# A change to a kernel

A Trainium2 kernel in Tile. Each change is traced through the code before it is run; then its result is given, and at the end why.

## The inputs

From the reference program:

~~~python
D_MODEL = 1024
BATCH = 1
SEQ = 256
DEPTH = 2
GRID_W = 64
CTX_LEN = 256
EPS = 1e-6
ROPE_THETA = 10000.0
Q_BLOCK = 128
LRU_WIDTH = 512
LRU_BLOCKS = 8
LRU_BLOCK = LRU_WIDTH // LRU_BLOCKS
CONV_W = 4
LRU_C = 8.0
MLA_HEADS = 8
MLA_Q_RANK = 256
MLA_KV_RANK = 128
MLA_NOPE = 64
MLA_ROPE = 32
MLA_V = 64
MLA_SCALE = (MLA_NOPE + MLA_ROPE) ** -0.5
GQA_HEADS = 8
GQA_KV_HEADS = 2
GQA_GROUP = GQA_HEADS // GQA_KV_HEADS
GQA_DIM = 64
GQA_SCALE = GQA_DIM ** -0.5
N_BRANCH = 3
BRANCH_W = 512
N_GROUPS = 4
EXPERTS_PER_GROUP = 8
N_EXPERTS = N_GROUPS * EXPERTS_PER_GROUP
TOP_K = 2
D_EXPERT = 256
KV_SIZES = (LRU_WIDTH, MLA_KV_RANK, MLA_ROPE, GQA_KV_HEADS * GQA_DIM, GQA_KV_HEADS * GQA_DIM)
Q_SIZES = (LRU_WIDTH, MLA_Q_RANK, GQA_HEADS * GQA_DIM, N_BRANCH * D_MODEL)
KV_SIDE = LRU_WIDTH + MLA_KV_RANK + MLA_ROPE + 2 * GQA_KV_HEADS * GQA_DIM
D_IN = KV_SIDE + LRU_WIDTH + MLA_Q_RANK + GQA_HEADS * GQA_DIM + N_BRANCH * D_MODEL
~~~

The reference program's inputs, by name, type and shape:

~~~text
x: float32 [1, 256, 1024]
c: float32 [1, 1024]
ctx: float32 [1, 256, 1024]
c_ctx: float32 [1024]
w_mod: float32 [2, 1024, 6144]
b_mod: float32 [2, 6144]
g_mix: float32 [2, 1024]
g_ffn: float32 [2, 1024]
w_in: float32 [2, 1024, 5280]
conv_w: float32 [2, 4, 512]
conv_b: float32 [2, 512]
lru_wa: float32 [2, 2, 8, 64, 64]
lru_ba: float32 [2, 2, 512]
lru_wi: float32 [2, 2, 8, 64, 64]
lru_bi: float32 [2, 2, 512]
lru_lambda: float32 [2, 2, 512]
mla_gq: float32 [2, 256]
mla_wuq: float32 [2, 256, 768]
mla_gkv: float32 [2, 128]
mla_wukv: float32 [2, 128, 1024]
gqa_gq: float32 [2, 64]
gqa_gk: float32 [2, 64]
w_branch: float32 [2, 3, 512, 1024]
w_out: float32 [2, 1024, 1024]
moe_wg: float32 [2, 1024, 4]
moe_bg: float32 [2, 4]
moe_we: float32 [2, 1024, 32]
moe_be: float32 [2, 32]
moe_w1: float32 [2, 32, 1024, 256]
moe_w3: float32 [2, 32, 1024, 256]
moe_w2: float32 [2, 32, 256, 1024]
g_final: float32 [1024]
~~~

## The kernel

This version passes the check below. Parts that the changes do not touch are left out, as marked.

~~~python
import math
import numpy as np
import concourse.bass as bass
import concourse.tile as tile
from concourse import mybir
F32 = mybir.dt.float32
F32R = mybir.dt.float32r
BF16 = mybir.dt.bfloat16
I32 = mybir.dt.int32
AF = mybir.ActivationFunctionType
ALU = mybir.AluOpType
AX = mybir.AxisListType.X
PSUM = bass.MemoryType.PSUM
D, SEQ, CTX, DEPTH = 1024, 256, 256, 2
EPS = 1e-6
CAP = 64
NE = 32
W_BLOCKS = [(0, 256), (256, 256), (512, 160), (672, 256), (928, 256), (1184, 256),
            (1440, 256), (1696, 256), (1952, 256)] + [(2208 + 256 * i, 256) for i in range(12)]
W_OFF = {}
_o = 0
for _c, _n in W_BLOCKS:
    W_OFF[_c] = (_o, _n)
    _o += 8 * _n
CI, CPM, CPG, CON, COH, CTR, CRT, CIO, CSL = 0, 128, 256, 384, 416, 448, 576, 1600, 1856
NC = 1872 + 32
SGM, SGF, SCW, SCB, SBA, SBI, SLM, SGQ, SGKV, SHQ, SHK, SBM, SBR, SWR = (
    0, 8, 16, 32, 36, 44, 52, 60, 62, 63, 64, 65, 113, 114)
NS = 114 + 8 * 36
class Net:
    def __init__(self, tc, ap, dbg=None):
        self.tc, self.nc, self.ap, self.dbg = tc, tc.nc, ap, dbg or {}
        self.fallback, self.nw, self.na = True, 3, (19, 20)
        self.wcnt = self.nx = 0
        self.nb1 = 16
    def ps(self, tag, shape=(128, 512), dt=F32, name=None):
        return self.pp.tile(list(shape), dt, tag=tag, name=name or "ps_" + tag)
    def tiny(self, shape, dt=F32, name="ty"):
        return self.ty.tile(list(shape), dt, name=name)
    def tiny1(self, shape, dt=F32, name="ty"):
        return self.ty1.tile(list(shape), dt, name=name)
    def dump(self, name, ap):
        if name in self.dbg:
            self.nc.sync.dma_start(self.dbg[name], ap)
    def mark(self, name, ins):
        if hasattr(self, "marks"):
            self.marks.append((name, ins.ins.name))
    def dumpi(self, name, i, ap):
        if name in self.dbg:
            self.nc.sync.dma_start(self.dbg[name][:, i, :], ap)
    def wblock(self, src, shape):
        n = self.wcnt % (self.nw + self.nx)
        self.wcnt += 1
        if n < self.nw:
            t = self.wp.tile([128, 2048], F32, tag="w", name="wblk")
        else:
            t = self.mo.tile([128, 2048], F32, tag="wx", name="wblk", bufs=self.nx)
        n = int(np.prod(shape))
        v = t[:, :n]
        if len(shape) == 2:
            v = v.rearrange("p (a b) -> p a b", b=shape[1])
        elif len(shape) == 3:
            v = v.rearrange("p (a b c) -> p a b c", b=shape[1], c=shape[2])
        if src is not None:
            self.nc.sync.dma_start(v, src)
        return v
    def win(self, l, c):
        off, n = W_OFF[c]
        return self.wblock(self.ap["w_in"][l, :, off:off + 8 * n].rearrange("p (k c) -> p k c", c=n), (8, n))
    def rsqrt(self, out, ms, shape):
        v = self.nc.vector
        y, t = out, self.tiny(shape, name="nt")
        v.tensor_scalar(y.bitcast(I32), ms.bitcast(I32), -0.5, 1597463007.0, op0=ALU.mult, op1=ALU.add)
        for _ in range(3):
            v.tensor_tensor(t, y, y, op=ALU.mult)
            v.scalar_tensor_tensor(t, t, -0.5, ms, op0=ALU.mult, op1=ALU.mult)
            v.scalar_tensor_tensor(y, t, 1.5, y, op0=ALU.add, op1=ALU.mult)
    def bcast_rows(self, ps, cols):
        for t, c in enumerate(cols):
            self.nc.tensor.transpose(ps[:, 128 * t:128 * t + 128], c, self.ident)
    def stat(self, p, j, off, T):
        sq = self.sqp.tile([128, 512], F32, tag="sq", name="sq")
        self.nc.scalar.activation(sq[:, :T], self.xT[:, j, off:off + T], AF.Square)
        q = j % 4
        self.nc.tensor.matmul(p[32 * q:32 * q + 32, :T], self.ones32, sq[:, :T], start=j < 4, stop=j >= 4)
    def rows(self):
        return self.sqp.tile([128, 512], F32, tag="rows", name="rows")
    def rstd(self, p, T, rows=None):
        nc, TT = self.nc, T // 128
        if rows is None:
            rows = self.rows()
            nc.vector.tensor_copy(rows[:, :T], p[:, :T])
        pc = self.ps("t", (128, 4, 128))
        for t in range(TT):
            nc.tensor.transpose(pc[:, t, :], rows[:, 128 * t:128 * t + 128], self.ident)
        ss = self.tiny([128, TT], name="ss")
        nc.vector.reduce_sum(ss, pc[:, :TT, :].rearrange("p t (c r) -> p t c r", r=32)[:, :, :, 0], axis=AX)
        ms = self.tiny([128, TT], name="ms")
        nc.vector.tensor_scalar(ms, ss, 1.0 / D, EPS, op0=ALU.mult, op1=ALU.add)
        r = self.tiny([128, TT], name="rs")
        self.rsqrt(r, ms, [128, TT])
        return r
    def rstd_b(self, r, T):
        pb = self.ps("m")
        self.bcast_rows(pb, [r[:, t:t + 1].to_broadcast([128, 128]) for t in range(T // 128)])
        return pb
    def norm(self, pb, off, T, G, SH, j, out):
        nc = self.nc
        for s in range(T // 256):
            r = 1 - s if T == 512 else 0
            c = slice(256 * s, 256 * s + 256)
            nc.vector.scalar_tensor_tensor(out[:, c], self.xT[:, j, off:off + T][:, c], G[:, j, r:r + 1], pb[:, c],
                                           op0=ALU.mult, op1=ALU.mult)
            nc.scalar.activation(out[:, c], out[:, c], AF.Identity, bias=SH[:, j, r:r + 1])
    def norm_split(self, pb, G, SH, j, hi, lo):
        nc = self.nc
        t = self.sqp.tile([128, 512], F32, tag="sq", name="hf")
        for s in range(2):
            c, sh = slice(256 * s, 256 * s + 256), SH[:, j, 1 - s:2 - s]
            nc.vector.scalar_tensor_tensor(t[:, c], self.xT[:, j, c], G[:, j, 1 - s:2 - s], pb[:, c],
                                           op0=ALU.mult, op1=ALU.mult)
            if j % 2:
                nc.scalar.activation(hi[:, c], t[:, c], AF.Identity, bias=sh)
                nc.vector.scalar_tensor_tensor(lo[:, c], t[:, c], sh, hi[:, c].bitcast(F32),
                                               op0=ALU.add, op1=ALU.subtract)
            else:
                nc.scalar.activation(t[:, c], t[:, c], AF.Identity, bias=sh)
        if j % 2 == 0:
            self.split(t, hi, lo, nc.gpsimd)
    def split(self, src, hi, lo, eng=None):
        self.nc.scalar.activation(hi, src, AF.Copy)
        if eng is None:
            self.nc.vector.tensor_tensor(lo, src, hi.bitcast(F32), op=ALU.subtract)
        else:
            self.gtt(lo, src, hi.bitcast(F32), ALU.subtract)
    def gtt(self, out, a, b, op):
        self.nc.gpsimd.tensor_tensor(out, a, b, op=op)
    def gcopy(self, out, a):
        self.nc.gpsimd.tensor_scalar(out, a, 1.0, None, op0=ALU.mult)
    def wsplit(self, w, c0, nk, m=128, eng=None):
        parts = []
        for k0 in range(0, nk, 4):
            t = self.mx.tile([128, 2, 4, 128], F32R, tag="sp", name="spl")
            hi, lo = t[:, 0, :, :m], t[:, 1, :, :m]
            self.split(w[:, k0:k0 + 4, c0:c0 + m], hi, lo, eng)
            parts += [(hi[:, k], lo[:, k]) for k in range(4)]
        return parts
    def dense(self, p, w, x, cs, first=True, last=True, mark=None):
        nk = len(x)
        for k in range(nk):
            (hi, lo), (xh, xl) = w[k], x[k]
            i = self.nc.tensor.matmul(p, hi, xh[:, cs], start=first and k == 0, stop=False)
            if k == 0 and mark:
                self.mark(mark, i)
            self.nc.tensor.matmul(p, hi, xl[:, cs], start=False, stop=False)
            self.nc.tensor.matmul(p, lo, xh[:, cs], start=False, stop=last and k == nk - 1)
    def gr(self, tag, name, dt=F32, shape=(128, 512)):
        return self.mx.tile(list(shape), dt, tag=tag, name=name)
    def gl(self, tag, name, dt=F32):
        return self.mx.tile([128, self.Tq], dt, tag="b" if tag == "a" and self.Tq == 256 else tag, name=name)
    def mod_steps(self, l, b):
        st = {}
        def step(k):
            if k == 0:
                st["p"] = self.ps("d")
            p = st["p"]
            w = self.wblock(self.ap["w_mod"][l, 128 * k:128 * k + 128, 2048 * b:2048 * b + 2048], (2048,))
            for c in range(4):
                self.nc.tensor.matmul(p[32 * c:32 * c + 32, :], self.csil[:, k, :], w[:, 512 * c:512 * c + 512],
                                      start=k == 0, stop=k == 7)
            if k == 7:
                self.mod_end(l, b, p)
        return [lambda k=k: step(k) for k in range(8)]
    def mod_first(self, l):
        nc, st = self.nc, {}
        def step(h, k2):
# ... lines 177 to 180 left out
            if place == "w":
                w = self.wblock(None, (2, 2, 512))
            elif place == "t":
                w = self.gr("lt", "wm", F32, (128, 4, 512)).rearrange("p (a b) c -> p a b c", b=2)
            else:
                w = None
            c0 = 512 * h
            if w is None:
                ws = [[self.gr("z", "wm") for _ in range(2)] for _ in range(2)]
                for i in range(2):
# ... lines 191 to 204 left out
            if k2 < 3:
                return
            v = nc.vector
            m = self.sqp.tile([128, 512], F32, tag="rows", name="mrow")
            v.tensor_copy(m[:, :256], p[:, :256])
            pt = self.ps("t", (128, 4, 128))
            for j in range(2):
                nc.tensor.transpose(pt[:, j, :], m[:, 128 * j:128 * j + 128], self.ident)
            M, sm = self.modT[l], self.small[l]
            dst = M[:, 0:16, :].rearrange("p (s h c j) r -> p h s c j r", h=2, c=2, j=2)[:, h]
            src = pt[:, 0:2].rearrange("p j (s c q) -> p s c j q", s=2, c=2)
            bm = sm[:, SBM:SBM + 16].rearrange("p (s h c j) -> p h s c j", h=2, c=2, j=2)[:, h]
            for i in range(2):
# ... lines 218 to 221 left out
    def mod_end(self, l, b, p):
        nc = self.nc
        m = self.sqp.tile([128, 512], F32, tag="rows", name="mrow")
        nc.vector.tensor_copy(m, p)
        pt = self.ps("t", (128, 4, 128))
        for j in range(4):
            nc.tensor.transpose(pt[:, j, :], m[:, 128 * j:128 * j + 128], self.ident)
        bm = self.small[l][:, SBM + 16 * b:SBM + 16 * b + 16].rearrange("p (c j) -> p c j", j=4)
        src = pt.rearrange("p j (c q) -> p c j q", q=32)
        dst = self.modT[l][:, 16 * b:16 * b + 16, :].rearrange("p (c j) r -> p c j r", j=4)
        for r in range(2):
            nc.vector.tensor_tensor(dst[:, :, :, r], src[:, :, :, r], bm, op=ALU.add)
        M, sm = self.modT[l], self.small[l]
        if b == 0:
            self.gain(M[:, 8:16, :], sm[:, SGM:SGM + 8])
        elif b == 1:
            nc.vector.tensor_scalar(M[:, 16:24, :], M[:, 16:24, :], 0.5, None, op0=ALU.mult)
        else:
            self.gain(M[:, 32:40, :], sm[:, SGF:SGF + 8])
            self.router_cols(l)
    def router_cols(self, l):
        nc, v = self.nc, self.nc.vector
        M, sm = self.modT[l], self.small[l]
        wr = sm[:, SWR:SWR + 288].rearrange("p (k c) -> p k c", c=36)
        for r in range(2 if l == 0 else 1):
            v.tensor_tensor(self.wrg[l][:, r], wr, M[:, 32:40, r:r + 1].to_broadcast([128, 8, 36]), op=ALU.mult)
        p = self.ps("t")
        for k in range(8):
# ... lines 250 to 253 left out
        for r in range(2):
            nc.tensor.transpose(p[:, r, :36], bc[:36, r:r + 1].to_broadcast([36, 128]), self.ident[:36, :36])
        v.tensor_copy(self.rrow[l], p[:, :, :36])
    def gain(self, sc, g):
        for r in range(2):
            self.nc.vector.scalar_tensor_tensor(sc[:, :, r], sc[:, :, r], 1.0, g, op0=ALU.add, op1=ALU.mult)
    def proj(self, tag, w, c0, m, cs, hT, mark=None, xs=None):
        p = self.ps(tag)
        self.dense(p[:m, cs], self.wsplit(w, c0, 8, m), hT, xs or cs, mark=mark)
        return p
    def mixer(self, l, pb):
        nc, tc = self.nc, self.tc
        v, s, g = nc.vector, nc.scalar, nc.gpsimd
        sm, M = self.small[l], self.modT[l]
        full = l == 0
        lo, Tq = (0, 512) if full else (256, 256)
        self.Tq = Tq
        L, A, Z = slice(lo, 512), slice(0, 512), slice(0, Tq)
# ... lines 272 to 282 left out
        def xsplit(kh, i):
            return self.wsplit(w[i // 2][:, 4 * kh:4 * kh + 4], 128 * (i % 2), 4)
        xw = [xsplit(0, i) for i in range(3)]
        hT = []
        for j in range(8):
            hi, lw = self.gr("h", "hTh", F32R), self.gr("h", "hTl", F32R)
            self.norm_split(pb, M[:, 8:16, :], M[:, 0:8, :], j, hi, lw)
            hT.append((hi, lw))
        mods = self.mod_steps(0, 1) + self.mod_steps(0, 2) if full else self.mod_steps(1, 2)
        def domods(n):
            for _ in range(min(n, len(mods))):
                mods.pop(0)()
        bd = []
        for i in range(4):
            t = self.mx.tile([128, 4, 128], F32, tag="z" if full else "a", name="bd")
# ... lines 298 to 319 left out
        wuq = self.mx.tile([128, 2, 768], F32, tag="wuq", name="wuq")
        nc.sync.dma_start(wuq, ap["mla_wuq"][l].rearrange("(k p) c -> p k c", p=128))
        wukv = self.mx.tile([128, 1024], F32, tag="wukv", name="wukv")
# ... lines 323 to 325 left out
        def lru(i2):
            A_, G_ = {}, {}
            T = self.gr("lt", "lt", F32, (128, 4, 512))
# ... lines 329 to 362 left out
        def sq_of(p, cs):
            q = self.sqp.tile([128, 512], F32, tag="sq", name="sqn")
            s.activation(q[:, cs], p[:, cs], AF.Square)
            return q
        def tok_major(rows, parts):
            pc = self.ps("t", (128, 4, 128))
            for t in range(4):
                n = parts(t)
                if n:
                    nc.tensor.transpose(pc[:, t, :n], rows[:n, 128 * t:128 * t + 128], self.ident[:n, :n])
            return pc
        def rope_in(x, n, perm, cs, sn, eng):
            pr = self.ps("m")
            nc.tensor.matmul(pr[:n, :256], perm[:n, :n], x[:n], start=True, stop=True)
            a = self.sqp.tile([128, 512], F32, tag="sq", name="ra")
            v.tensor_tensor(a[:n, :256], pr[:n, :256], sn[:n], op=ALU.mult)
            if eng is v:
                v.tensor_tensor(x[:n], x[:n], cs[:n], op=ALU.mult)
            else:
                self.gtt(x[:n], x[:n], cs[:n], ALU.mult)
            v.tensor_tensor(x[:n], x[:n], a[:n, :256], op=ALU.add)
# ... lines 384 to 390 left out
        rows = self.sqp.tile([128, 512], F32, tag="rows", name="rows")
# ... lines 392 to 408 left out
        ms = self.tiny([128, 4, 2], name="mms")
# ... lines 410 to 414 left out
        pb = self.ps("m")
        self.bcast_rows(pb, [mrs[:, t, 0:1].to_broadcast([128, 128]) for t in range(4)])
        v.tensor_tensor(ckv, ckv, pb, op=ALU.mult)
        self.dump(f"ckv{l}", ckv)
        domods(0 if full else 2)
        gel = []
        def gates(i2):
            w = self.win(l, 928 + 256 * i2)
            for i in (2 * i2, 2 * i2 + 1):
                p = self.proj("acc", w, 128 * (i % 2), 128, L, hT)
                a, x = self.gl("z", "ga"), self.gl("gt", "gx")
                s.activation(x, p[:, L], AF.Copy)
                s.activation(a, p[:, L], AF.Square, scale=0.044715 ** 0.5)
                v.scalar_tensor_tensor(a, a, 1.0, x, op0=ALU.add, op1=ALU.mult)
                s.activation(a, a, AF.Tanh, scale=0.7978845608028654)
                v.scalar_tensor_tensor(a, a, 1.0, x, op0=ALU.add, op1=ALU.mult)
                gel.append(a)
# ... lines 432 to 447 left out
        def merge(b, j, y):
# ... lines 449 to 462 left out
            v.scalar_tensor_tensor(gt, gt, 1.0, pp[:, L], op0=ALU.add, op1=ALU.mult)
            self.gtt(zT[j], zT[j], gt, ALU.add)
            if b == 2:
                hi, lw = self.gl("a", "zh", F32R), self.gl("a", "zl", F32R)
                self.split(zT[j], hi, lw)
                zs[j] = (hi, lw)
        def softmax(pS, n, rs):
            nb = self.tiny([128, 1], name="nb")
            v.reduce_max(nb, pS[:, :n], axis=AX, negate=True)
            v.tensor_tensor(nb, nb, rs, op=ALU.mult)
            P = self.gr("a", "P")
            sm_ = self.tiny([128, 1], name="sm")
            s.activation(P[:, :n], pS[:, :n], AF.Exp, bias=nb, scale=rs, accum_out=sm_)
            r = self.tiny([128, 1], name="r")
            v.reciprocal(r, sm_)
            v.tensor_scalar(P[:, :n], P[:, :n], r, None, op0=ALU.mult)
            return P
        def attend(qk, vcols, po, rs):
            for st in range(t0 // 2, 2):
                nk = 256 * (st + 1)
                Ps = [[], []]
                for hh in range(2):
                    for qt in range(2):
                        pS = self.ps("s")
                        a = 256 * st + 128 * qt - lo
                        n = len(qk[hh])
                        for m, (q_, k_) in enumerate(qk[hh]):
                            nc.tensor.matmul(pS[:, :nk], q_[:, a:a + 128], k_[:, :nk], start=m == 0, stop=m == n - 1)
                        Ps[hh].append(softmax(pS, nk, rs(2 * st + qt, hh)))
                for c2 in range(nk // 256):
                    PT = []
                    for hh in range(2):
                        pt = self.ps("t", (128, 2, 256))
                        for cc in range(2):
                            for qt in range(2):
                                c = 2 * c2 + cc
                                nc.tensor.transpose(pt[:, cc, 128 * qt:128 * qt + 128],
                                                    Ps[hh][qt][:, 128 * c:128 * c + 128], self.ident)
                        t_ = self.gr("a", "PT", F32, (128, 2, 256))
                        s.activation(t_, pt, AF.Copy)
                        PT.append(t_)
                    for cc in range(2):
# ... lines 505 to 508 left out
        def y_split(ys):
            out = []
            for i in range(4):
                hi, lw = self.gl("y", "yh", F32R), self.gl("y", "yl", F32R)
                self.split(ys[:, i], hi, lw)
                out.append((hi, lw))
            return out
        steps = [(0, j) for j in range(8)]
        def fill(y, n):
            for _ in range(n):
                b, j = steps.pop(0)
                merge(b, j, y)
                domods(-(-len(mods) // (24 - 8 * b - j)))
        if full:
            self.mods1 = self.mod_steps(1, 1)
            mods += self.mod_steps(1, 0) + self.mods1[:0]
        y1 = self.gr("lt", "y1", F32, (128, 4, Tq))
        KTs = [[self.gr("a", "KT") for _ in range(2)] for _ in range(2)]
        for k in KTs[0] + KTs[1]:
            self.gcopy(k[64:96, :], kr[:32, :])
        for i in range(4):
# ... lines 530 to 536 left out
            V = self.gr("a", "V", F32, (128, 4, 128))
            p = self.ps("m", (128, 4, 128))
            for t in range(4):
                nc.tensor.matmul(p[:, t, :], ckv[:, 128 * t:128 * t + 128], wukv[:, 512 + 128 * i:640 + 128 * i],
                                 start=True, stop=True)
            s.activation(V, p, AF.Copy)
            QT = [self.gl("a", "QT") for _ in range(2)]
            KT = KTs[i % 2]
# ... lines 545 to 547 left out
            for hh in range(2):
                s.activation(QT[hh][0:64], p[64 * hh:64 * hh + 64, L], AF.Copy)
                h4 = (2 * i + hh) % 4
                self.gcopy(QT[hh][64:96], qr[32 * h4:32 * h4 + 32])
            p2 = self.ps("m")
            nc.tensor.matmul(p2, wukv[:, 128 * i:128 * i + 128], ckv, start=True, stop=True)
            for hh in range(2):
                v.tensor_copy(KT[hh][0:64, :], p2[64 * hh:64 * hh + 64, :])
# ... lines 556 to 566 left out
        pa = self.ps("m")
        nc.tensor.matmul(pa[0:32, :], self.onesh, q, start=True, stop=True)
        rows = self.sqp.tile([128, 512], F32, tag="rows", name="rows")
        v.tensor_copy(rows[:32, :], pa[:32, :])
        pc = tok_major(rows, lambda t: 32)
        ms = self.tiny([128, 4, 2], name="kms")
        v.tensor_scalar(ms, pc[:, :, 0:2], 1.0 / 64, EPS, op0=ALU.mult, op1=ALU.add)
        krs = self.tiny([128, 4, 2], name="krs")
        self.rsqrt(krs, ms, [128, 4, 2])
        rope_in(gk[:, 256:], 128, self.permG, self.cosG, self.sinG, v)
        p = self.proj("acc", w, 128, 128, A, hT)
        gvT = self.gr("a", "gvT")
        s.activation(gvT, p, AF.Copy)
        pb = self.ps("m")
        for t in range(4):
            for hh in range(2):
                nc.tensor.matmul(pb[64 * hh:64 * hh + 64, 128 * t:128 * t + 128],
                                 krs[:, t, hh:hh + 1].to_broadcast([128, 64]), self.ident, start=True, stop=True)
        v.tensor_tensor(gk, gk, pb, op=ALU.mult)
        kh, kl = [[self.gr("a", "gk" + n, F32R) for _ in range(2)] for n in "hl"]
        for kv in range(2):
            r, o = slice(64 * kv, 64 * kv + 64), slice(64 - 64 * kv, 128 - 64 * kv)
            self.split(gk[r], kh[kv][r], kl[kv][r])
            s.activation(kh[kv][o], gk[r], AF.Copy)
            self.gcopy(kl[kv][o], kl[kv][r].bitcast(F32))
        gq = []
        pa = self.ps("m")
        for i in range(4):
# ... lines 595 to 599 left out
            s.activation(x, p[:, L], AF.Identity, scale=self.gqs[l][:, 2:3])
            nc.tensor.matmul(pa[32 * i:32 * i + 32, L], self.onesh, q[:, L], start=True, stop=True)
            gq.append(x)
        rows = self.sqp.tile([128, 512], F32, tag="rows", name="rows")
        v.tensor_copy(rows[:, L], pa[:, L])
        pc = tok_major(rows, lambda t: 128 if t >= t0 else 0)
        ms = self.tiny([128, 4, 8], name="qms")
        v.tensor_scalar(ms[:, t0:].rearrange("p t (c r) -> p t c r", r=2),
                        pc[:, t0:, :].rearrange("p t (c r) -> p t c r", r=32)[:, :, :, 0:2],
                        1.0 / 64, EPS, op0=ALU.mult, op1=ALU.add)
        qrs = self.tiny([128, 4, 8], name="qrs")
        self.rsqrt(qrs[:, t0:], ms[:, t0:], [128, 4 - t0, 8])
        pv_ = self.ps("t", (128, 4, 128))
        for t in range(4):
            nc.tensor.transpose(pv_[:, t, :], gvT[:, 128 * t:128 * t + 128], self.ident)
        gv = self.gr("a", "gv", F32, (128, 4, 128))
        s.activation(gv, pv_, AF.Copy)
        for i in range(4):
            rope_in(gq[i][:, Tq - 256:], 128, self.permG, self.cosG, self.sinG, g)
        steps += [(1, j) for j in range(8)]
        y2 = self.gr("lt", "y2", F32, (128, 4, Tq))
        for i in range(4):
            po = self.ps("o")
            kv = i // 2
            qk = []
            for hh in range(2):
                q = self.gl("a", "qs", F32R)
                r, o = slice(64 * hh, 64 * hh + 64), slice(64 - 64 * hh, 128 - 64 * hh)
                self.split(gq[i][r], q[r], q[o])
                qk.append([(q, kh[kv]), (q[r], kl[kv][r])])
            attend(qk, lambda c, hh: gv[:, c, 64 * kv:64 * kv + 64], po, lambda t, hh: qrs[:, t, 2 * i + hh:2 * i + hh + 1])
            v.tensor_copy(y2[:, i], po[:, L])
            fill(y1, 2)
        y2 = y_split(y2)
        steps += [(2, j) for j in range(8)]
        fill(y2, 8)
        domods(99)
        T2 = 512 if l == 0 else 256
        x2 = 512 - T2
        pst, prt = self.ps("m"), self.ps("o")
        def tail(j):
            self.stat(pst, j, x2, T2)
            for r in range(T2 // 256):
                nc.tensor.matmul(prt[:36, 256 * r:256 * r + 256], self.wrg[l][:, 1 - r if T2 == 512 else 0, j, :],
                                 self.xT[:, j, x2 + 256 * r:x2 + 256 * r + 256], start=j + r == 0, stop=j == 7,
                                 skip_group_check=True)
        for j in range(8):
            if j % 2 == 0:
                w = self.wblock(ap["w_out"][l, :, 2048 * (j // 2):2048 * (j // 2) + 2048]
                                .rearrange("p (k c) -> p k c", c=256), (8, 256))
            p = self.proj("acc", w, 128 * (j % 2), 128, L, zs, f"wo{j}", Z)
            self.residual(j, p, lo, Tq, lo, M[:, 16:24, :])
            if j:
                tail(j - 1)
        tail(7)
        return pst, prt
    def residual(self, j, p, plo, T, xlo, G):
        for s in range(T // 256):
            x = self.xT[:, j, xlo + 256 * s:xlo + 256 * s + 256]
            r = 1 if xlo + 256 * s < 256 else 0
            self.nc.vector.scalar_tensor_tensor(x, p[:, plo + 256 * s:plo + 256 * s + 256], G[:, j, r:r + 1], x,
                                                op0=ALU.mult, op1=ALU.add)
    def route(self, l, p, rs, T):
        nc = self.nc
        v, s, g = nc.vector, nc.scalar, nc.gpsimd
        TT = T // 128
        lt = self.sqp.tile([128, 512], F32, tag="rows", name="lgT")
        s.activation(lt[:36, :T], p[:36, :T], AF.Copy)
        pt = self.ps("t", (128, 4, 128))
        for t in range(TT):
            nc.tensor.transpose(pt[:, t, :36], lt[:36, 128 * t:128 * t + 128], self.ident[:36, :36])
        Lg = self.tiny1([128, TT, 36], name="Lg")
        for t in range(TT):
            r = (1 if t < 2 else 0) if T == 512 else 0
            v.scalar_tensor_tensor(Lg[:, t, :], pt[:, t, :36], rs[:, t:t + 1], self.rrow[l][:, r, :],
                                   op0=ALU.mult, op1=ALU.add)
        gl, el = Lg[:, :, 0:4], Lg[:, :, 4:36]
        def b(x, n):
            return x[:, :, None].to_broadcast([128, TT, n])
        def io(n):
            return self.iota[:, None, :n].to_broadcast([128, TT, n])
        def first(eq, n, nm):
            cand = self.tiny1([128, TT, n], name=nm + "c")
            v.scalar_tensor_tensor(cand, eq, -64.0, io(n), op0=ALU.mult, op1=ALU.add)
            i = self.tiny1([128, TT], name=nm + "i")
            v.tensor_reduce(i, cand, axis=AX, op=ALU.min)
            oh = self.tiny1([128, TT, n], name=nm + "o")
            v.tensor_tensor(oh, cand, b(i, n), op=ALU.is_equal)
            return i, oh
        gm = self.tiny1([128, TT], name="gm")
        v.reduce_max(gm, gl, axis=AX)
        gd = self.tiny1([128, TT, 4], name="gd")
        v.tensor_tensor(gd, gl, b(gm, 4), op=ALU.subtract)
        ge = self.tiny1([128, TT, 4], name="ge")
        s.activation(ge, gd, AF.Exp)
# ... lines 695 to 719 left out
        kp = self.mo.tile([128, 4, TT], F32, tag="kp", name="kp")
# ... lines 721 to 727 left out
        ek = self.mo.tile([128, 2, TT], F32, tag="ek", name="ek")
        for k, i in enumerate((i1, i2)):
            v.scalar_tensor_tensor(ek[:, k, :], gi, 8.0, i, op0=ALU.mult, op1=ALU.add)
        v.tensor_scalar(ek, ek, 576.0, None, op0=ALU.add)
# ... lines 732 to 742 left out
        rk = self.mo.tile([128, 2, TT], F32, tag="rk", name="rk")
# ... lines 744 to 749 left out
        mci = self.mo.tile([128, 1], I32, tag="mci", name="mci")
        v.tensor_scalar(mci, mc, -0.498, None, op0=ALU.add)
        return kp, ek, rk, mci
    def keys(self, kp, ek, rk, T):
        nc, TT = self.nc, T // 128
        v = nc.vector
        a = self.tiny([128, 2, TT], name="ka")
        v.tensor_scalar(a, rk, 0.0, -1e6, op0=ALU.is_lt, op1=ALU.mult)
# ... lines 758 to 762 left out
        kr = self.mo.tile([128, 4, T], F32, tag="krow", name="krow")
        for i in range(4):
            p = self.ps("t")
            self.bcast_rows(p, [kp[:, i, t:t + 1].to_broadcast([128, 128]) for t in range(TT)])
            nc.scalar.activation(kr[:, i, :T], p[:, :T], AF.Copy)
        return kr
    def experts(self, l, T, xlo, hh, kp, krow):
        nc = self.nc
        v, s, g = nc.vector, nc.scalar, nc.gpsimd
        TT = T // 128
        GF = self.modT[l][:, 40:48, :]
        ap = self.ap
        XG, W, H, CB, OB = {}, {}, {}, {}, {}
        def load(P):
            def blk(n, e, k):
                return self.wblock(ap[n][l, e].rearrange("(p k) f -> p k f", k=k), (k, 2048 // k))
            es = (2 * P, 2 * P + 1)
            W[P] = [[blk(n, e, k) for e in es] for n, k in (("moe_w1", 8), ("moe_w3", 8), ("moe_w2", 2))]
        def gather(q):
            kq = self.tiny([128, 2, TT], name="kq")
            v.tensor_scalar(kq, kp[:, 0:2, :], float(-256 * q), None, op0=ALU.add)
            G = self.mo.tile([128, TT, 256], F32R, tag="G", name="G", bufs=1)
# ... lines 785 to 788 left out
            xg = self.mo.tile([128, 8, 256], F32, tag="xg", name="xg", bufs=2)
            for j2 in range(4):
                p = self.ps("acc", (128, 2, 256))
                for jj in range(2):
                    j = 2 * j2 + jj
                    n = 0
                    for part in range(2):
                        for t in range(TT):
                            nc.tensor.matmul(p[:, jj, :], hh[part][:, t, j, :], G[:, t, :],
                                             start=n == 0, stop=n == 2 * TT - 1)
                            n += 1
                s.activation(xg[:, 2 * j2:2 * j2 + 2, :], p, AF.Copy)
            XG[q] = xg
        def combiner(P):
            sid = self.sid[:, P:P + 1]
            Cp = self.mo.tile([128, T], F32R, tag="C", name="C", bufs=4)
# ... lines 805 to 808 left out
            for k in range(2):
                junk = self.sqp.tile([128, 512], F32, tag="sq", name="junk")
# ... lines 811 to 815 left out
        def up(P):
# ... lines 817 to 827 left out
            th = self.mo.tile([128, 256], F32, tag="th", name="th", bufs=2)
            s.activation(th, ph[:, 0, :], AF.Tanh, scale=0.5)
            v.scalar_tensor_tensor(th, th, 1.0, ph[:, 0, :], op0=ALU.add, op1=ALU.mult)
            he = self.mo.tile([128, 256], F32, tag="he", name="he", bufs=2)
            v.scalar_tensor_tensor(he, th, CB[P][1], ph[:, 1, :], op0=ALU.mult, op1=ALU.mult)
            H[P] = he
        def down(P):
            he, ws = H.pop(P), W.pop(P)
            pt = self.ps("t", (128, 2, 128))
            hv = he.rearrange("p (f k) -> p k f", k=2)
            for k in range(2):
                nc.tensor.transpose(pt[:, k, :], hv[:, k, :], self.ident)
            hT = self.mo.tile([128, 2, 128], F32, tag="heT", name="heT", bufs=2)
            v.tensor_copy(hT, pt)
            ob = [self.mo.tile([128, 1024], F32R, tag="ob", name="ob", bufs=6) for _ in range(2)]
            for half in range(2):
# ... lines 844 to 851 left out
        def combine(Ps, tail=None):
            o, c = [OB.pop(P) for P in Ps], [CB.pop(P) for P in Ps]
            m = 2 * len(Ps)
            for j in range(8):
                p = self.ps("acc")
                for n in range(m):
                    nc.tensor.matmul(p[:, :T], o[n // 2][n % 2][:, 128 * j:128 * j + 128], c[n // 2][0][:, :T],
                                     start=n == 0, stop=n == m - 1)
                self.residual(j, p, 0, T, xlo, GF)
                if tail:
                    tail(j)
        for P in range(16):
# ... lines 864 to 871 left out
            if P % 2 == 0:
                if P:
                    down(P - 1)
            elif P < 15:
                if q:
                    combine((2 * q - 2, 2 * q - 1))
# ... lines 878 to 884 left out
    def moe_end(self, l):
        nc = self.nc
        v, s = nc.vector, nc.scalar
        if l < DEPTH - 1:
            p = self.ps("m")
            return lambda j: self.stat(p, j, 0, 512), lambda: v.tensor_copy(self.nrow, p)
        ps = [[self.ps("s"), self.ps("s")], [self.ps("o"), self.ps("m")]]
        def tail(j):
            for t in range(2):
                nc.tensor.transpose(ps[t][j // 4][:, 128 * (j % 4):128 * (j % 4) + 128],
                                    self.xT[:, j, 256 + 128 * t:384 + 128 * t], self.ident)
        def end():
            ss = self.tiny([128, 2, 2], name="fss")
            for t in range(2):
                for h in range(2):
                    sq = self.sqp.tile([128, 512], F32, tag="sq", name="fsq")
                    s.activation(sq, ps[t][h], AF.Square, accum_out=ss[:, t, h:h + 1])
            ms = self.tiny([128, 2], name="fms")
            v.tensor_tensor(ms, ss[:, :, 0], ss[:, :, 1], op=ALU.add)
            v.tensor_scalar(ms, ms, 1.0 / D, EPS, op0=ALU.mult, op1=ALU.add)
            r = self.tiny([128, 2], name="frs")
            self.rsqrt(r, ms, [128, 2])
            for t in range(2):
                ot = self.mo.tile([128, 1024], F32, tag="ob", name="ot", bufs=6)
# ... lines 909 to 914 left out
    def moe(self, l, pst, prt):
        nc, tc = self.nc, self.tc
        v, s = nc.vector, nc.scalar
        T = 512 if l == 0 else 256
        xlo = 512 - T
        TT = T // 128
        M = self.modT[l]
        if l == DEPTH - 1:
            self.grow = self.mo.tile([128, D], F32, tag="grow", name="grow")
            nc.scalar.dma_start(self.grow, self.ap["gfin"].to_broadcast([128, D]))
        rs = self.rstd(pst, T)
        kp, ek, rk, mci = self.route(l, prt, rs, T)
        pb = self.rstd_b(rs, T)
        if l == 0:
            for m in self.mods1[0:]:
                m()
        hh = [self.mo.tile([128, TT, 8, 128], F32R, tag=f"hh{i}", name=f"hh{i}") for i in range(2)]
        for j4 in range(2):
            hb = [self.mo.tile([128, 2, 512], F32, tag="ob", name="hT2", bufs=6) for _ in range(2)]
            hT = [hb[j // 2][:, j % 2, :T] for j in range(4)]
            for j in range(4):
                self.norm(pb, xlo, T, M[:, 32:40, :], M[:, 24:32, :], 4 * j4 + j, hT[j])
            for t in range(TT):
                p = self.ps("acc", (128, 4, 16, 8))
                for jj in range(4):
                    nc.tensor.transpose(p[:, jj], hT[jj][:, 128 * t:128 * t + 128], self.ident)
                hi, lw = [h[:, t, :, 64 * j4:64 * j4 + 64] for h in hh]
                p = p.rearrange("p j a k -> p k (j a)")
                s.activation(hi, p, AF.Copy)
                f = self.sqp.tile([128, 8, 64], F32, tag="sq", name="hraw")
                s.activation(f, p, AF.Copy)
                self.gtt(lw, f, hi.bitcast(F32), ALU.subtract)
        krow = self.keys(kp, ek, rk, T)
        if l < DEPTH - 1:
            self.nrow = self.rows()
        self.experts(l, T, xlo, hh, kp, krow)
        if self.fallback:
# ... lines 952 to 957 left out
    def build(self):
        nc, tc, ap = self.nc, self.tc, self.ap
        v, s, g = nc.vector, nc.scalar, nc.gpsimd
        import contextlib
        es = contextlib.ExitStack()
        with es:
            cp = es.enter_context(tc.tile_pool(name="cp", bufs=1))
            self.ty = es.enter_context(tc.tile_pool(name="ty", bufs=2))
            self.ty1 = es.enter_context(tc.tile_pool(name="ty1", bufs=1))
            sqp = es.enter_context(tc.tile_pool(name="sqp", bufs=1)).tile
            self.sqp = type("SQ", (), {"tile": staticmethod(
                lambda sh, dt, tag, name: sqp(sh, dt, tag=tag, name=name, bufs={"sq": 3, "rows": 1}[tag]))})
            self.wp = es.enter_context(tc.tile_pool(name="wp", bufs=self.nw))
            self.pp = es.enter_context(tc.tile_pool(name="pp", bufs=1, space=PSUM))
# ... lines 972 to 974 left out
            cin = cp.tile([128, 16], F32, name="cin")
            nc.scalar.dma_start(cin, ap["cvec"])
            self.cp = cp
            self.cst = cst = cp.tile([128, NC], F32, name="cst")
            nc.scalar.dma_start(cst[:, :CTR], ap["consts"][:, :CTR])
            self.small = [cp.tile([128, NS], F32, name=f"small{l}") for l in range(DEPTH)]
            nc.scalar.dma_start(self.small[0], ap["small"][0])
            self.ident = cst[:, CI:CI + 128]
            self.permM = cst[:, CPM:CPM + 128]
            self.permG = cst[:, CPG:CPG + 128]
            self.ones32 = cst[:, CON:CON + 32]
            self.onesh = cst[:, COH:COH + 32]
            self.cosM, self.sinM, self.cosG, self.sinG = [cst[:, CRT + 256 * i:CRT + 256 * i + 256] for i in range(4)]
            self.iota = cst[:, CIO:CIO + 256]
            self.sid = cst[:, CSL:CSL + 16]
            th = cp.tile([128, 16], F32, name="cth")
            s.activation(th, cin[:, 0:16], AF.Tanh, scale=0.5)
            v.scalar_tensor_tensor(th, th, 1.0, cin[:, 0:16], op0=ALU.add, op1=ALU.mult)
            self.csil = cp.tile([128, 8, 32], F32, name="csil")
            v.tensor_scalar(self.csil[:, :, 0], th[:, 0:8], 0.5, None, op0=ALU.mult)
            v.tensor_scalar(self.csil[:, :, 1:], th[:, 8:16][:, :, None].to_broadcast([128, 8, 31]), 0.5, None,
                            op0=ALU.mult)
            self.modT = [cp.tile([128, 48, 2], F32, name=f"modT{l}") for l in range(DEPTH)]
            self.wrg = [cp.tile([128, 2 - l, 8, 36], F32, name=f"wrg{l}") for l in range(DEPTH)]
            self.rrow = [cp.tile([128, 2, 36], F32, name=f"rrow{l}") for l in range(DEPTH)]
            self.xT = cp.tile([128, 8, 512], F32, name="xT")
            for l in range(DEPTH):
                with tc.tile_pool(name="mx", bufs=1) as mx:
                    mt = mx.tile
                    nbm = {"h": 16, "y": 8, "z": 8, "a": self.na[l], "b": self.nb1, "lt": 1, "gt": 2, "sp": 3,
                           "wuq": 1, "wukv": 1}
                    self.mx = type("MX", (), {"tile": staticmethod(
                        lambda sh, dt, tag, name, bufs=None: mt(sh, dt, tag=tag, name=name, bufs=nbm[tag]))})
                    if l == 0:
                        pb = self.load_x()
                    else:
                        pb = self.rstd_b(self.rstd(None, 512, self.nrow), 512)
                    pst, prt = self.mixer(l, pb)
                self.dump(f"xm{l}", self.xT)
                with tc.tile_pool(name="mo", bufs=1) as mo:
                    self.mo = mo
                    self.wcnt, self.nx = 0, (4, 7)[l]
                    self.moe(l, pst, prt)
                self.wcnt = self.nx = 0
                self.dump(f"xe{l}", self.xT)
    def load_x(self):
        nc, ap = self.nc, self.ap
        src = [ap["ctx"][0, 0:128], ap["ctx"][0, 128:256], ap["x"][0, 0:128], ap["x"][0, 128:256]]
        pst = self.ps("m")
        xs = []
        for h in range(2):
            for t in range(4):
                x = self.gr("y", "xs")
                nc.sync.dma_start(x, src[t][:, 512 * h:512 * h + 512])
                xs.append(x)
        for j in range(8):
            p = self.ps("acc", (128, 4, 128))
            for t in range(4):
                nc.tensor.transpose(p[:, t, :], xs[4 * (j // 4) + t][:, 128 * (j % 4):128 * (j % 4) + 128], self.ident)
            (nc.vector.tensor_copy if j % 2 else nc.scalar.copy)(self.xT[:, j, :].rearrange("p (t q) -> p t q", q=128), p)
        for j in range(8):
            self.stat(pst, j, 0, 512)
        return self.rstd_b(self.rstd(pst, 512), 512)
    def late_consts(self):
        nc, ap, cp, cst = self.nc, self.ap, self.cp, self.cst
        v = nc.vector
        nc.sync.dma_start(cst[:, CTR:], ap["consts"][:, CTR:])
        nc.sync.dma_start(self.small[1], ap["small"][1])
        self.tri = cp.tile([128, 128], BF16, name="tri")
        v.tensor_copy(self.tri, cst[:, CTR:CTR + 128])
        self.onesb = cp.tile([128, 128], BF16, name="onesb")
        v.memset(self.onesb, 1.0)
        self.lru_sp, self.lru_sn, self.hba, self.hbi, self.gqs = [], [], [], [], []
        for l in range(DEPTH):
            self.prep_cols(cp, l)
    def prep_cols(self, cp, l):
        nc = self.nc
        v, s = nc.vector, nc.scalar
        sm = self.small[l]
        lam = sm[:, SLM:SLM + 8]
        a = cp.tile([128, 8], F32, name=f"la{l}")
        v.tensor_scalar(a, lam, -1.0, None, op0=ALU.mult)
        v.tensor_tensor(a, a, lam, op=ALU.min)
        e = cp.tile([128, 8], F32, name=f"le{l}")
        s.activation(e, a, AF.Exp)
        d = cp.tile([128, 8], F32, name=f"ld{l}")
        v.tensor_scalar(d, e, 2.0, None, op0=ALU.add)
        v.reciprocal(d, d)
        v.tensor_tensor(e, e, d, op=ALU.mult)
        v.tensor_tensor(d, e, e, op=ALU.mult)
        acc = cp.tile([128, 8], F32, name=f"lc{l}")
        n = 8
        v.tensor_scalar(acc, d, 1.0 / (2 * n + 1), 1.0 / (2 * n - 1), op0=ALU.mult, op1=ALU.add)
        for i in range(n - 2, -1, -1):
            v.tensor_tensor(acc, acc, d, op=ALU.mult)
            v.tensor_scalar(acc, acc, 1.0 / (2 * i + 1), None, op0=ALU.add)
        v.tensor_tensor(acc, acc, e, op=ALU.mult)
        m = cp.tile([128, 8], F32, name=f"lm{l}")
        v.tensor_scalar(m, lam, -1.0, 0.0, op0=ALU.mult, op1=ALU.max)
        v.scalar_tensor_tensor(acc, acc, 2.0, m, op0=ALU.mult, op1=ALU.add)
        sp = cp.tile([128, 8], F32, name=f"lsp{l}")
        v.tensor_scalar(sp, acc, 2.0, None, op0=ALU.mult)
        self.lru_sp.append(sp)
        sn = cp.tile([128, 8], F32, name=f"lsn{l}")
        v.tensor_scalar(sn, acc, -4.0, None, op0=ALU.mult)
        self.lru_sn.append(sn)
        hb = cp.tile([128, 16], F32, name=f"hb{l}")
# ... lines 1082 to 1084 left out
        gq = cp.tile([128, 3], F32, name=f"gqs{l}")
# ... lines 1086 to 1088 left out
def _rope(n, rot):
    f32 = np.float32
    rows = n // 64
    row = np.repeat(np.arange(rows), 64).astype(f32)
    col = np.tile(np.arange(64), rows).astype(f32)
    q = rot // 4
    fr = (f32(10000.0) ** (-np.arange(q, dtype=f32) / f32(q))).astype(f32)
    ang = np.concatenate([row[:, None] * fr, col[:, None] * fr], -1)
    return np.cos(ang).astype(f32), np.sin(ang).astype(f32)
def _consts():
# ... lines 1099 to 1110 left out
    c[:, CTR:CTR + 128] = (p[:, None] < p[None, :])
    for i, rot in enumerate((32, 64)):
        cs, sn = _rope(SEQ, rot)
        h = rot // 2
# ... lines 1115 to 1119 left out
def _cols(a):
    a = np.asarray(a)
    return a.reshape(-1, 128).T
def prepare(I):
    I = {k: np.asarray(a) for k, a in I.items()}
# ... lines 1125 to 1128 left out
    for l in range(DEPTH):
# ... lines 1130 to 1150 left out
        wi = I["w_in"][l].reshape(8, 128, -1)
        for c, (off, n) in W_OFF.items():
            w_in[l, :, off:off + 8 * n] = wi[:, :, c:c + n].transpose(1, 0, 2).reshape(128, 8 * n)
        for gi, nm in enumerate(("lru_wa", "lru_wi")):
            for d in range(2):
                for b in range(8):
# ... lines 1157 to 1173 left out
def kernel(**inputs):
    import concourse.bacc as _bacc
    from concourse.bass_utils import run_bass_kernel_spmd as _run
    ins = prepare(inputs)
    nc = _bacc.Bacc("TRN2", target_bir_lowering=False, num_devices=1)
    ap = {k: nc.dram_tensor(k, a.shape, mybir.dt.from_np(a.dtype), kind="ExternalInput").ap() for k, a in ins.items()}
    ap["out"] = nc.dram_tensor("out_0_dram", (1, SEQ, D), F32, kind="ExternalOutput").ap()
    with tile.TileContext(nc) as tc:
        net = Net(tc, ap)
        net.build()
    r = _run(nc, [ins], core_ids=[0])
    return r.results[0]["out_0_dram"]
~~~

## The check

Each version is built for the chip and then run in the instruction-level simulator with its race detector on. The run must end, and the outputs must be finite and agree with the reference within bounds. A version can fail by a data race, a semaphore race, a deadlock, NaN or inf, wrong values, a read of memory that it has not written, or a refusal by the build. The simulator fills memory that was never written with NaN and refuses most reads of bytes that still belong to an earlier tile. Tile gives a tile its slot at its first write; tiles of one tag take their slots in the order in which the code first writes them, while other ready work may be reordered; a deadlock over slots is found when the kernel is built. The race detector takes semaphore waits and drains, with what follows from them, as order. Queue order serves between TensorE's matmuls and transposes, except in the row-tile case below; on another engine it does not order a compute instruction's write after an earlier compute instruction's read, whatever the distance. It also counts as data races, when nothing orders them, two engines on one PSUM bank and 32-partition quadrant, reads included; two matmuls from different row tiles of one tiling mode into one bank and quadrant; and two Pool instructions in which different Q7 cores both read or both write the same 16 partitions, the cores being counted from each operand's start partition. A wait on an engine's compute instruction covers its earlier compute instructions. Most reads of SBUF or PSUM bytes last written under another tensor's name are refused, padding included.

## Change 1, to the kernel above

~~~diff
--- before.py
+++ after.py
@@ -83,20 +83,33 @@
         self.nc.scalar.activation(sq[:, :T], self.xT[:, j, off:off + T], AF.Square)
         q = j % 4
         self.nc.tensor.matmul(p[32 * q:32 * q + 32, :T], self.ones32, sq[:, :T], start=j < 4, stop=j >= 4)
+    def stat_add(self, p, j, off, T):
+        nc = self.nc
+        sq = self.rows() if j == 0 else self.sqp.tile([128, 512], F32, tag="sq", name="sq")
+        nc.scalar.activation(sq[:, :T], self.xT[:, j, off:off + T], AF.Square)
+        if j == 0:
+            self.ssum = sq
+        elif j < 7:
+            self.gtt(self.ssum[:, :T], self.ssum[:, :T], sq[:, :T], ALU.add)
+        else:
+            for t in range(T // 128):
+                for i, q in enumerate((self.ssum, sq)):
+                    nc.tensor.matmul(p[:, t:t + 1], q[:, 128 * t:128 * t + 128], self.ones32[:, :1],
+                                     start=i == 0, stop=i == 1)
     def rows(self):
         return self.sqp.tile([128, 512], F32, tag="rows", name="rows")
-    def rstd(self, p, T, rows=None):
+    def row_sums(self, rows, T):
         nc, TT = self.nc, T // 128
-        if rows is None:
-            rows = self.rows()
-            nc.vector.tensor_copy(rows[:, :T], p[:, :T])
         pc = self.ps("t", (128, 4, 128))
         for t in range(TT):
             nc.tensor.transpose(pc[:, t, :], rows[:, 128 * t:128 * t + 128], self.ident)
         ss = self.tiny([128, TT], name="ss")
         nc.vector.reduce_sum(ss, pc[:, :TT, :].rearrange("p t (c r) -> p t c r", r=32)[:, :, :, 0], axis=AX)
+        return ss
+    def rstd(self, ss, T):
+        TT = T // 128
         ms = self.tiny([128, TT], name="ms")
-        nc.vector.tensor_scalar(ms, ss, 1.0 / D, EPS, op0=ALU.mult, op1=ALU.add)
+        self.nc.vector.tensor_scalar(ms, ss[:, :TT], 1.0 / D, EPS, op0=ALU.mult, op1=ALU.add)
         r = self.tiny([128, TT], name="rs")
         self.rsqrt(r, ms, [128, TT])
         return r
@@ -638,11 +651,15 @@
         x2 = 512 - T2
         pst, prt = self.ps("m"), self.ps("o")
         def tail(j):
-            self.stat(pst, j, x2, T2)
+            self.stat_add(pst, j, x2, T2)
+            if j % 2 == 0:
+                return
             for r in range(T2 // 256):
-                nc.tensor.matmul(prt[:36, 256 * r:256 * r + 256], self.wrg[l][:, 1 - r if T2 == 512 else 0, j, :],
-                                 self.xT[:, j, x2 + 256 * r:x2 + 256 * r + 256], start=j + r == 0, stop=j == 7,
-                                 skip_group_check=True)
+                for i in range(2):
+                    nc.tensor.matmul(prt[64 * i:64 * i + 36, 256 * r:256 * r + 256],
+                                     self.wrg[l][:, 1 - r if T2 == 512 else 0, j - 1 + i, :],
+                                     self.xT[:, j - 1 + i, x2 + 256 * r:x2 + 256 * r + 256], start=j + r == 1,
+                                     stop=j == 7, skip_group_check=True)
         for j in range(8):
             if j % 2 == 0:
                 w = self.wblock(ap["w_out"][l, :, 2048 * (j // 2):2048 * (j // 2) + 2048]
@@ -664,10 +681,12 @@
         v, s, g = nc.vector, nc.scalar, nc.gpsimd
         TT = T // 128
         lt = self.sqp.tile([128, 512], F32, tag="rows", name="lgT")
-        s.activation(lt[:36, :T], p[:36, :T], AF.Copy)
+        self.nc.gpsimd.memset(lt[:100, :T], 0.0)
+        for i in range(2):
+            s.activation(lt[64 * i:64 * i + 36, :T], p[64 * i:64 * i + 36, :T], AF.Copy)
         pt = self.ps("t", (128, 4, 128))
         for t in range(TT):
-            nc.tensor.transpose(pt[:, t, :36], lt[:36, 128 * t:128 * t + 128], self.ident[:36, :36])
+            nc.tensor.matmul(pt[:, t, :36], lt[:100, 128 * t:128 * t + 128], self.fold[:100], start=True, stop=True)
         Lg = self.tiny1([128, TT, 36], name="Lg")
         for t in range(TT):
             r = (1 if t < 2 else 0) if T == 512 else 0
@@ -1008,7 +1027,7 @@
                     if l == 0:
                         pb = self.load_x()
                     else:
-                        pb = self.rstd_b(self.rstd(None, 512, self.nrow), 512)
+                        pb = self.rstd_b(self.rstd(self.row_sums(self.nrow, 512), 512), 512)
                     pst, prt = self.mixer(l, pb)
                 self.dump(f"xm{l}", self.xT)
                 with tc.tile_pool(name="mo", bufs=1) as mo:
@@ -1034,7 +1053,9 @@
             (nc.vector.tensor_copy if j % 2 else nc.scalar.copy)(self.xT[:, j, :].rearrange("p (t q) -> p t q", q=128), p)
         for j in range(8):
             self.stat(pst, j, 0, 512)
-        return self.rstd_b(self.rstd(pst, 512), 512)
+        rows = self.rows()
+        nc.vector.tensor_copy(rows, pst)
+        return self.rstd_b(self.rstd(self.row_sums(rows, 512), 512), 512)
     def late_consts(self):
         nc, ap, cp, cst = self.nc, self.ap, self.cp, self.cst
         v = nc.vector
@@ -1042,6 +1063,8 @@
         nc.sync.dma_start(self.small[1], ap["small"][1])
         self.tri = cp.tile([128, 128], BF16, name="tri")
         v.tensor_copy(self.tri, cst[:, CTR:CTR + 128])
+        self.fold = cp.tile([128, 36], F32, name="fold")
+        v.tensor_tensor(self.fold, self.ident[:, :36], self.ident[:, 64:100], op=ALU.add)
         self.onesb = cp.tile([128, 128], BF16, name="onesb")
         v.memset(self.onesb, 1.0)
         self.lru_sp, self.lru_sn, self.hba, self.hbi, self.gqs = [], [], [], [], []
~~~

### Trace

1. The hunks in order.
- `stat_add`: new. Square into tag "rows" (j=0) or "sq"; Pool adds; at j=7 matmuls into `pst[:, t:t+1]` (PSUM tag "m").
- `row_sums`/`rstd`: split; `rstd` takes `ss` directly, which may be PSUM.
- `tail`: router matmuls at odd j into `prt` (tag "o") partitions 0:36 and 64:100, `start=j + r == 1`.
- `route`: Pool memset of `lt[:100]` (tag "rows"), two ACT copies, matmul with `fold[:100]` into `pt` (tag "t").
- `build`, `load_x`: callers adapted; `rows` copied in `load_x`.
- `late_consts`: `fold` [128,36] in `cp`.

2. `load_x` and `build`. `rows = self.rows()`, `tensor_copy(rows, pst)`, `row_sums(rows, 512)` is the old sequence at T=512. All four quadrants of `pst` are written by `stat` (q=0..3, columns 0:512). For layer 1, `row_sums(self.nrow, 512)` equals the old branch with `rows` given. `ss[:, :TT]` is the whole [128,4] tile. Both callers compute what they did before.

3. Slot of tag "rows" (`bufs` 1). Does `ssum` wait on a tile that is never released? Order of first writes in a layer, the first two kinds interleaved, and the tiles of `load_x` and `mod_first` aside:
- mixer `rows` tiles, read by `tok_major`;
- `mrow` tiles of `mod_end`, drained by `domods(99)`, which stands before the `w_out` loop;
- `ssum`, written at tail(0), last read by the matmuls of tail(7);
- `lt` in `route`, last read by the fold matmuls;
- `self.mods1[0:]` `mrow` in `moe`, then `self.nrow`, read by `row_sums` at the start of layer 1.
Between tail(0) and tail(7) the loop runs `wblock`, `proj`, `residual` and `stat_add`; none takes "rows". The memset of `lt` waits for tail(7)'s matmuls, which need only the Pool adds j=1..6 and the Square of j=7, all written earlier. `rstd(pst, T)` no longer takes a "rows" tile. Each holder is finished before the next is first written, so there is no cycle.

4. Tag "sq" (`bufs` 3). j=1..6: each tile is freed by its Pool add; j=7 by the matmuls. Seven tiles rotate over three slots, each wait pointing backwards.

5. Pool add. `gtt(ssum, ssum, sq)`: all operands SBUF, fp32, partitions 0..127 from start 0, so core k touches partitions 16k..16k+15 on each operand. The chain j=1..6 is a read after write on one tile, for which Tile generates the semaphores. No PSUM operand reaches Pool.

6. Sums in `pst`. At j=7, `ssum` holds squares of chunks 0..6 and `sq` chunk 7. T=512: t=0..3; T=256: t=0..1. Each matmul: lhsT [128,128], rhs `ones32[:, :1]` [128,1], output [128,1], token on the partition. Does t=1's `start` spoil t=0? The Trainium skill, "PSUM — Partial Sum Buffer", states that a first matmul clears the written-bits of the bank on its quadrants and leaves data. Order: t0/i0 start, t0/i1 add, t1/i0 start, t1/i1 add. Column 0 is complete before t1 clears its bit and is never written again. `rstd` reads `ss[:, :TT]`, columns 0..TT-1, all written on 128 partitions; one PSUM tensor input on DVE is legal. `_consts` is partly left out; `stat` uses `ones32` as a column-sum operand and the old code read its output row r=0, which is the column used here. The value is the sum over 1024 features, scaled by `1.0 / D`.

7. Router accumulation, layer 0 (T2=512). Output 64i:64i+36 touches quadrants 0,1 for i=0 and 2,3 for i=1.
- j=1, r=0: j+r=1, start for both i. i=0 clears quadrants 0,1, writes columns 0:256 with chunk 0. i=1 clears quadrants 2,3 only, writes chunk 1. The groups do not share a quadrant.
- j=1, r=1: j+r=2, no start; columns 256:512 have clear bits, so both overwrite.
- j=3: j+r=3,4; chunks 2 and 3 add. j=5: chunks 4, 5. j=7: chunks 6, 7 with stop.
- j=0, r=1 would also give 1, but even j returns first.
Layer 1 (T2=256): only r=0; start at j=1. `wrg[1][:, 0]` is in range. Partitions 0:36 hold even chunks, 64:100 odd chunks. Both matmuls have K=128 from partition 0, so they are one row tile with differing column tiles, and queue order serves. Output start 64 is among the 0/32/64/96 positions. tail(j) follows `residual(j)`, so `xT[:, j-1]` and `xT[:, j]` are final when read.

8. `lt` writes. Memset covers partitions 0..99, columns :T; the ACT copies overwrite 0:36 and 64:100; the matmul reads `lt[:100, 128t:128t+128]`, t<TT. Every byte read is written under `lgT`, including gap rows 36..63, which are 0.0 and so bring no NaN. The copies read only `p[0:36]` and `p[64:100]`, columns :T, which step 7 shows written. Memset before copy is a cross-engine write after write on one tile, which Tile tracks. Is `p[64:100]` legal for ACT? It starts at quadrant 2, spans 36 partitions, input and output aligned; the span lies inside the half 64..127. Is a Pool memset of 100 partitions from 0 legal? The Trainium skill does not say; the start is 0 and the target SBUF. Pool neighbours: before it the adds on `ssum`, the same slot, ordered through the release of `ssum` after the matmuls; cores count from start 0 in both. Next printed is the `gtt` on `hh`, other tiles.

9. `fold`. `fold[p,c] = ident[p,c] + ident[p,64+c]`: 1 at p=c and p=64+c, c<36. Then `pt[tok,c] = lt[c,tok] + lt[64+c,tok]`, even plus odd chunks, the full logit. Both DVE inputs start at partition 0. K=100, M=128, N=36, lhsT and rhs both from partition 0. Each t is its own start/stop group in bank "t"; data of earlier t survive. The call of `late_consts` is in left-out lines; it also creates `gqs`, which `mixer` uses, so `fold` exists before `route`. An fp32 matmul replaces an exact transpose; any rounding touches logits only, and `pb` in the mixer already passes `krs` through such an identity matmul, a plain product with 1.0.

10. PSUM holders and removed waits. The removed `tensor_copy` and transposes in `rstd` take one "t" use and one "rows" use with them; `pst` is now released by `tensor_scalar`, before `rstd_b` takes "m". DVE reads `pst` while ACT reads `prt`: two live tiles, two banks. Both ACT copies of `prt` depend on the j=7 matmuls, and Tile serializes same-bank pairs of engines within a tensor. SBUF grows by 36×4 = 144 bytes per partition, padded to 160; the total cannot be formed.

11. Weighing. No fault follows from the printed lines. Possible risks, ranked: a check on the interleaved groups (`skip_group_check=True` is set) or the 36-wide output at partition 64, the N=1 and K=100 matmuls, SBUF space. The riskiest new access is the read `lt[:100, ...]` over rows 36..63, closed by `memset(lt[:100, :T], 0.0)`. The version is expected to pass.

Verdict before the run: it passes the check (chance of passing: 80 in 100).

### Result

The version passed the check.

## Why change 1 passed

A near version failed with a data race:

~~~text
PsumBankConflict: PSUM bank conflict (core 0): PE WRITE(ps_t_4650) and the earlier PE WRITE(ps_t_4650) both use PSUM bank 3, partitions 0-31, and nothing orders them: the earlier instruction is PE instruction #2228 and engine PE is only synchronized with PE instructions through #2223. PSUM collision: two Tensor Engine matmuls from different row tiles (stationary operands at SBUF partitions 0 and 64, tiling mode 64x128) write the same PSUM bank quadrant (partitions 0-127 and 0-127) without ordering. The PE array runs different row tiles of one tiling mode concurrently; on trn2 this is NRT error 1004 (PSUM_COLLISION) at 4 or more fp32 columns per matmul and silently wrong sums at 1-2 columns.
[cut]
~~~

From that version to this one:

~~~diff
--- before.py
+++ after.py
@@ -682,11 +682,10 @@
         TT = T // 128
         lt = self.sqp.tile([128, 512], F32, tag="rows", name="lgT")
+        self.nc.gpsimd.memset(lt[:100, :T], 0.0)
         for i in range(2):
             s.activation(lt[64 * i:64 * i + 36, :T], p[64 * i:64 * i + 36, :T], AF.Copy)
         pt = self.ps("t", (128, 4, 128))
         for t in range(TT):
-            for i in range(2):
-                nc.tensor.matmul(pt[:, t, :36], lt[64 * i:64 * i + 36, 128 * t:128 * t + 128],
-                                 self.ident[64 * i:64 * i + 36, 64 * i:64 * i + 36], start=i == 0, stop=i == 1)
+            nc.tensor.matmul(pt[:, t, :36], lt[:100, 128 * t:128 * t + 128], self.fold[:100], start=True, stop=True)
         Lg = self.tiny1([128, TT, 36], name="Lg")
         for t in range(TT):
@@ -1065,4 +1064,6 @@
         self.tri = cp.tile([128, 128], BF16, name="tri")
         v.tensor_copy(self.tri, cst[:, CTR:CTR + 128])
+        self.fold = cp.tile([128, 36], F32, name="fold")
+        v.tensor_tensor(self.fold, self.ident[:, :36], self.ident[:, 64:100], op=ALU.add)
         self.onesb = cp.tile([128, 128], BF16, name="onesb")
         v.memset(self.onesb, 1.0)
~~~

The change splits the router logits into even chunks at partitions 0:36 and odd chunks at 64:100 of `prt`, so `route` has to add the two halves. That sum is the place most open to a fault.

The near version added them with two matmuls into `pt[:, t, :36]`, with stationary operands `lt[64 * i:64 * i + 36, ...]` starting at partitions 0 and 64. The message names these: "stationary operands at SBUF partitions 0 and 64, tiling mode 64x128", both writing `ps_t_4650` in bank 3. The rule comes from the check and the message, and the Trainium skill, "PSUM — Partial Sum Buffer", agrees: different row tiles of one tiling mode may not write one bank and quadrant without synchronisation, and queue order does not supply it.

This version issues one matmul per `t`, with `lt[:100, 128 * t:128 * t + 128]` and `self.fold[:100]`, both from partition 0. All writes to `pt` come from one row tile, where queue order serves. `fold` holds 1 at p=c and p=64+c, so the contraction forms the sum.

The wider read takes in rows 36..63, which `memset(lt[:100, :T], 0.0)` writes under `lgT`; a version with this wider read but without that line is not run. The `prt` matmuls in `tail` differ only in column tile. Behaviour on the chip is not run.

The trace in hindsight. The forecast was right. Step 9 decided it with "K=100, M=128, N=36, lhsT and rhs both from partition 0", though it did not state that this keeps `pt` within one row tile; step 7 applied that rule only to `prt`. Step 8 closed rows 36..63.

The result settles, for the builder and simulator, the doubts of step 11 (output at partition 64, N=1 and K=100 matmuls, SBUF space) and the 100-partition Pool memset of step 8. Step 6 rested on `ones32` from the partly left-out `_consts`, step 9 on the unprinted call of `late_consts`, and step 3 on left-out parts of `moe`.

To carry over. When a change sums partial results kept at different partition offsets by matmuls into one PSUM tile, compare the start partitions and tiling modes of the matmuls, since different row tiles of one tiling mode into one bank and quadrant are not ordered by the TensorE queue. If one wider matmul replaces them, check that every row in its contraction range, the gap included, is written under that tile's name.
